# A change to a kernel

A Trainium2 kernel in Tile. Each change is traced through the code before it is run; then its result is given, and at the end why.

## The inputs

From the reference program:

~~~python
D_MODEL = 1024
BATCH = 1
SEQ = 512
DEPTH = 2
N_EVEN = (DEPTH + 1) // 2
N_ODD = DEPTH // 2
EPS = 1e-6
RET_HEADS = 4
RET_DK = 64
RET_DV = 128
RET_CHUNK = 128
ROPE_BASE = 10000.0
SB_HEADS = 8
SB_DH = 64
SB_BLOCK = 128
HG_HEADS = 4
HG_DK = 128
HG_DV = 128
HG_CHUNK = 16
LRU_WIDTH = 512
LRU_BLOCKS = 8
LRU_BW = LRU_WIDTH // LRU_BLOCKS
CONV_W = 4
LRU_C = 8.0
RET_QK = RET_HEADS * RET_DK
RET_V = RET_HEADS * RET_DV
SB_W = SB_HEADS * SB_DH
EVEN_SIZES = (RET_QK, RET_QK, RET_V, RET_V, SB_W, SB_W, SB_W, SB_W)
EVEN_IN = sum(EVEN_SIZES)
EVEN_MIX = RET_V + SB_W
HG_KW = HG_HEADS * HG_DK
HG_VW = HG_HEADS * HG_DV
ODD_SIZES = (HG_KW, HG_KW, HG_VW, HG_VW, LRU_WIDTH, LRU_WIDTH)
ODD_IN = sum(ODD_SIZES)
ODD_MIX = HG_VW + LRU_WIDTH
CHUNK = 64
Q_BLOCK = 128
RMS_EPS = 1e-6
LN_EPS = 1e-5
ROPE_THETA = 500000.0
ROPE_FRACTION = 4
DIFF_HEADS = D_MODEL // 256
DIFF_HEAD_DIM = 64
DIFF_WIDTH = DIFF_HEADS * 2 * DIFF_HEAD_DIM
CONV_CHANNELS = D_MODEL - DIFF_WIDTH
def setup_inputs(seed=0):
    out = dict(first_inputs(seed))
    for name, value in second_inputs(seed + 1).items():
        if name != "x":
            out[name + "_2"] = value
    return out
def setup_inputs(seed=0):
    import zlib
    import numpy as np
    out = dict(_drawn_inputs(seed))
    spreads = {}
    factors = {'lru_b_a': 8.0,
     'lru_b_x': 8.0,
     'l0_mix_pre_2': 2.997,
     'l0_mix_post_2': 4.586,
     'l0_lambda_q1_2': 8.0,
     'l0_lambda_k1_2': 2.816,
     'l0_subln_2': 5.475,
     'l0_dw_b_2': 2.994,
     'l0_conv_ln_g_2': 6.013,
     'l0_conv_ln_b_2': 5.709,
     'l0_ffn_pre_2': 4.205,
     'l0_ffn_post_2': 6.075,
     'l1_mix_pre_2': 5.314,
     'l1_mix_post_2': 24.255,
     'l1_a_re_2': 64.0,
     'l1_a_im_2': 27.192,
     'l1_log_dt_2': 30.0,
     'l1_b_re_2': 39.528,
     'l1_b_im_2': 37.12,
     'l1_c_re_2': 38.24,
     'l1_c_im_2': 37.624,
     'l1_b_glu_2': 64.0,
     'l1_q_norm_2': 8.0,
     'l1_kv_norm_2': 7.259,
     'l1_ffn_pre_2': 15.855,
     'l1_ffn_post_2': 33.86}
    for name, (base, spread) in spreads.items():
        noise = np.random.default_rng([zlib.crc32(name.encode()), seed]).standard_normal(out[name].shape)
        drawn = base * np.exp(spread * noise) if base else spread * noise
        out[name] = __import__('jax').numpy.asarray(drawn.astype(out[name].dtype))
    for name, factor in factors.items():
        out[name] = (out[name] * factor).astype(out[name].dtype)
    return out
~~~

## The kernel

This version passes the check below. Parts that the changes do not touch are left out, as marked.

~~~python
import math
from contextlib import ExitStack
import concourse.bass as bass
import concourse.tile as tile
from concourse import mybir
from concourse._compat import with_exitstack
F32 = mybir.dt.float32
F32R = mybir.dt.float32r
BF16 = mybir.dt.bfloat16
I32 = mybir.dt.int32
AF = mybir.ActivationFunctionType
ALU = mybir.AluOpType
AX = mybir.AxisListType
PSUM = bass.MemoryType.PSUM
P = 128
S = 512
# ... lines 17 to 26 left out
MAGIC = 12582912.0
# ... lines 28 to 42 left out
class Net:
    def __init__(self, ctx, tc, A, out):
        self.tc, self.nc, self.A, self.out = tc, tc.nc, A, out
        pool = lambda name, **k: ctx.enter_context(tc.tile_pool(name=name, **k))
        self.cst_p = pool("cst", bufs=1)
# ... lines 48 to 51 left out
        self.ps = pool("ps", bufs=1, space=PSUM)
        self.d_p = pool("dram", bufs=1, space=bass.MemoryType.DRAM)
# ... lines 54 to 63 left out
        self.ident = self.cst[:, C_ID : C_ID + P]
# ... lines 65 to 72 left out
        self.eps, self.zero, self.one, self.hpi = (self.k[:, i : i + 1] for i in range(4))
# ... lines 74 to 76 left out
    def v(self, name, i=0, n=1):
        o = V_OFF[name] + i
        return self.vec[:, o : o + n]
    def U(self, w=512, dt=F32, name="u"):
        return self.u_p.tile([P, UW], dt, tag="u", name=self.nm(name))[:, :w]
    def A4(self, dt=F32, name="a"):
        return self.a_p.tile([P, 4, 512], dt, tag="a", name=self.nm(name))
    def junk(self, w):
        return self.u_p.tile([P, 1024], BF16, tag="j", bufs=2, name=self.nm("j"))[:, :w]
    def st(self, w=4, name="s"):
        return self.s_p.tile([P, 16], F32, tag="s", name=self.nm(name))[:, :w]
    def bank(self, which, name="ps"):
        return self.ps.tile([P, 512], F32, tag=which, bufs=self.banks[which], name=self.nm(name))
# ... lines 90 to 93 left out
    def lo(self, l, src, h):
# ... lines 95 to 118 left out
    def mm3(self, out, a, b, first, last, hold=None):
# ... lines 120 to 151 left out
        self.nc.scalar.activation(r, ss, AF.Sqrt, bias=self.eps, scale=1.0 / n)
# ... lines 153 to 155 left out
        V = self.nc.vector
# ... lines 157 to 159 left out
        for _ in range(3):
# ... lines 161 to 164 left out
    def tr(self, out, in_):
        self.nc.tensor.transpose(out, in_, self.ident)
    def bcast(self, row, n, after=None, dst=None):
# ... lines 168 to 177 left out
    def prenorm(self, b, pre, after=None):
# ... lines 179 to 185 left out
        for j in range(2):
            xs = self.U(name="xs")
            nc.vector.scalar_tensor_tensor(xs, xb[:, j * 512 : j * 512 + 512], r, pre[j], ALU.mult, ALU.mult)
            pt = self.pb("pt")
# ... lines 190 to 195 left out
    def first(self, pre):
# ... lines 197 to 215 left out
    def load_x(self, after=None, first=None):
# ... lines 217 to 222 left out
    def hold(self, r, after):
        self.tc.add_manual_dep(r.ins, after.ins.name, mybir.DependencyInfo(mybir.DependencyClass.NoSync, mybir.DependencyReason.DATA),
                               reason="keeps its tile free until then")
    def xb(self, b):
        return self.x[b // 2][:, 2 * (b % 2) : 2 * (b % 2) + 2]
    def outp(self, name, order, lhs, post, pre, tail=7, last=False, nbig=4, in_turn=False):
# ... lines 229 to 232 left out
        first = []
# ... lines 234 to 290 left out
    def pair(self, mms):
        rs = [mm() for mm in mms]
# ... lines 293 to 295 left out
    def evac_wt(self, wt, w, tb):
        pt = self.bank("W", "pw")
        for sb in range(tb + 1):
# ... lines 299 to 330 left out
    def gate_mix(self, o, tb, ps, half):
# ... lines 332 to 335 left out
        pt = self.bank("W", "pg")
# ... lines 337 to 342 left out
    def softmax_rows(self, ps, N, chunked=True):
# ... lines 344 to 348 left out
        self.last_e = nc.scalar.activation(e[:, :N], ps[:, :N], AF.Exp, bias=nm[:, 0:1], accum_out=nm[:, 1:2])
        return e, nm[:, 1:2]
    def rope(self, dst, v, tb, nh, half, cols, nsrc=None):
        nc = self.nc
        co, si, ns = cols
        tab = lambda c: self.cst[:, c + tb * half : c + tb * half + half]
# ... lines 355 to 364 left out
    def even1(self):
# ... lines 366 to 375 left out
        def stick(p):
# ... lines 377 to 396 left out
            for sb in range(NB):
                for hh, wt in enumerate(wts):
                    r = slice(64 * hh, 64 * hh + 64)
                    h = 2 * p + hh
                    nc.tensor.matmul(po[r, sb * P :], lhsT=sv[:, sb, h * 64 : h * 64 + 64], rhs=wt[:, sb, sb * P :],
                                     start=sb == 0, stop=sb == 3)
            nc.scalar.copy(osb[:, p], po)
        self.projT("e1t", range(0, 4), keep, halves=True)
        self.projS("e1sv", 512, lambda tb, ps: nc.scalar.copy(sv[:, tb], ps))
# ... lines 406 to 419 left out
        def rqk(tb, ps):
# ... lines 421 to 423 left out
            pt = self.bank("W", "pt")
            for k in range(4):
                self.tr(pt[:, k * P : k * P + P], r[:, k * P : k * P + P])
            nc.scalar.copy(qkT[:, :, tb * P : tb * P + P], pt.rearrange("p (k t) -> p k t", k=4))
# ... lines 428 to 431 left out
        nc.sync.dma_start(dec, self.A["dec"])
        ats = []
        for p in range(2):
            ats += [self.A4(name="at") for _ in range(2)]
            for jb in range(NB):
                N = S - jb * P
                ps = [self.bank("Z", "sc") for _ in range(2)]
                self.pair([lambda r=slice(64 * hh, 64 * hh + 64), z=ps[hh]: nc.tensor.matmul(
# ... lines 440 to 445 left out
        self.projS("e1rv", 512, lambda tb, ps: nc.scalar.copy(rv[:, tb], ps))
# ... lines 447 to 450 left out
    def odd1(self):
        nc = self.nc
        V = nc.vector
        lb = self.cst_p.tile([P, 8], F32, name="lbt")
        self.hold(V.tensor_tensor(lb[:, 0:4], self.v("lb", 0, 4), self.v("lb", 0, 4), ALU.subtract), self.start)
# ... lines 456 to 458 left out
        V.tensor_tensor(lb[:, 0:4], lb[:, 0:4], lb[:, 0:4], ALU.subtract)
        V.tensor_scalar(lb[:, 4:8], lb[:, 0:4], -1.0, 1.0, ALU.mult, ALU.add)
        sp = self.cst_p.tile([P, 24], F32, name="spt")
        c = [sp[:, 4 * i : 4 * i + 4] for i in range(6)]
        lam = self.v("lam", 0, 4)
        self.hold(V.tensor_scalar(c[1], lam, -1.0, None, ALU.mult), self.start)
# ... lines 465 to 475 left out
        self.hold(V.tensor_scalar(c[5], lam, -1.0, 0.0, ALU.mult, ALU.max), self.start)
# ... lines 477 to 482 left out
        nc.sync.dma_start(msk, self.A["msk"])
# ... lines 484 to 486 left out
        def head(i, ps):
            h = i // 2
            if i % 2 == 0:
                f, k = self.U(name="f"), self.U(name="k")
                with self.prio(1000):
                    nc.scalar.activation(f, ps, AF.Sigmoid)
                    nc.scalar.activation(k, ps, AF.Sigmoid, scale=-1.0)
# ... lines 494 to 512 left out
        def start(f, k, q, kq):
            at = self.A4(name="at")
            pd = self.bank("Z", "pd")
# ... lines 516 to 519 left out
            V.tensor_tensor(dg, pd.rearrange("p (c t) -> p c t", c=4), self.ident.unsqueeze(1).to_broadcast([P, 4, P]), ALU.mult)
            return dict(at=at, dgv=dgv, dg=dg, q=q, k=k, tot=f, tots=self.U(511, name="tots"), to=0)
        def level(lev, z):
            at, dgv, dg, q, k, tot = (z[n] for n in ("at", "dgv", "dg", "q", "k", "tot"))
            H = 1 << lev
            nb = S // (2 * H)
            qv = q.rearrange("p (n a x) -> p n a x", a=2, x=H)
            kv = k.rearrange("p (n a x) -> p n a x", a=2, x=H)
            pl = self.bank("Z", "pl")
            if lev < 7:
                for c4 in range(NB):
                    rh = q[:, c4 * P : c4 * P + P].rearrange("p (n a x) -> p n a x", a=2, x=H)[:, :, 1]
                    nc.tensor.matmul(pl[:, c4 * 64 : c4 * 64 + 64].rearrange("p (n x) -> p n x", x=H),
                                     lhsT=k[:, c4 * P : c4 * P + P], rhs=rh, start=True, stop=True)
                V.copy_predicated(dg.rearrange("p c (n a x) -> p c n a x", a=2, x=H)[:, :, :, 1],
                                  mski[:, lev].rearrange("p (n x) -> p n x", x=H).unsqueeze(1).to_broadcast([P, 4, 64 // H, H]),
                                  pl[:, 0:256].rearrange("p (c n x) -> p c n x", c=4, x=H))
            elif lev == 7:
                for n in range(2):
                    nc.tensor.matmul(pl[:, n * P : n * P + P], lhsT=k[:, 2 * n * P : 2 * n * P + P],
                                     rhs=q[:, (2 * n + 1) * P : (2 * n + 2) * P], start=True, stop=True)
                    nc.scalar.copy(dgv[:, 2 * n, 2 * n + 1], pl[:, n * P : n * P + P])
            else:
                for n in range(2):
                    nc.tensor.matmul(pl[:, n * 256 : n * 256 + 256], lhsT=k[:, n * P : n * P + P], rhs=q[:, 256:], start=True, stop=True)
                nc.scalar.copy(at[:, 0:2, 256:], pl.rearrange("p (s t) -> p s t", s=2))
                return
            tv = tot.rearrange("p (n a) -> p n a", a=2)
            bc = lambda a: tv[:, :, a : a + 1].to_broadcast([P, nb, H])
            V.tensor_tensor(qv[:, :, 1], qv[:, :, 1], bc(0), ALU.mult)
            V.tensor_tensor(kv[:, :, 0], kv[:, :, 0], bc(1), ALU.mult)
            z["tot"] = z["tots"][:, z["to"] : z["to"] + nb]
            z["to"] += nb
            V.tensor_tensor(z["tot"], tv[:, :, 0], tv[:, :, 1], ALU.mult)
# ... lines 554 to 556 left out
        hi = self.A4(name="hi")
        self.projS("o1hi", 512, lambda tb, ps: nc.scalar.copy(hi[:, tb], ps))
        ohg = self.A4(name="ohg")
        self.heads([hb[h] for h in range(4)], hi, ohg)
        bd = self.A4(name="bd")
        nc.sync.dma_start(bd[:, 0:2], self.A["bd"])
        xcv, rg, tg, mu = (self.A4(name=n) for n in ("xc", "rg", "tg", "mu"))
        hl = xcv
        def lru(i, ps):
# ... lines 566 to 568 left out
            nc.scalar.copy(xp[:, 3:515], ps)
# ... lines 570 to 573 left out
            pa, px = self.bank("Z", "pa"), self.bank("Z", "px")
            nc.tensor.matmul(pa, lhsT=bd[:, 0, t * P : t * P + P], rhs=xc, start=True, stop=True)
            nc.tensor.matmul(px, lhsT=bd[:, 1, t * P : t * P + P], rhs=xc, start=True, stop=True)
            nc.scalar.activation(r, pa, AF.Sigmoid, bias=self.v("ba", t))
            ig = self.U(name="ig")
            nc.scalar.activation(ig, px, AF.Sigmoid, bias=self.v("bx", t))
# ... lines 580 to 582 left out
        def scan(t):
# ... lines 584 to 587 left out
            V.scalar_tensor_tensor(r, r, 2.0, e, ALU.subtract, ALU.mult)
# ... lines 589 to 597 left out
        at = self.last_gate
        for t, src, f, sc in [(t, rg, AF.Exp, nsp8[:, t : t + 1]) for t in range(4)] + [(t, mu, AF.Sqrt, 1.0) for t in range(4)]:
            with self.prio(1000):
                r = nc.scalar.activation(src[:, t], src[:, t], f, scale=sc)
            self.hold(r, at)
# ... lines 603 to 605 left out
        def lgate(i, ps):
# ... lines 607 to 610 left out
            if t == 0:
                self.hold(r, at)
            V.tensor_tensor(g, g, hl[:, t], ALU.mult)
            self.split(*self.mix(4 + t), g)
        for i in range(12, 16):
            self.projT("o1t", [i], lgate, tags="Z")
        self.order = list(range(8))
    def even2(self):
        nc = self.nc
        V = nc.vector
        lq = self.cst_p.tile([P, 8], F32, name="lqt")
        self.hold(V.tensor_tensor(lq[:, 0:2], self.v("lq", 0, 2), self.v("lq", 2, 2), ALU.mult), self.start)
        ones = self.ones
        pl = self.bank("Z", "plam")
        nc.tensor.matmul(pl[:, 0:2], lhsT=ones, rhs=lq[:, 0:2], start=True, stop=True)
        nc.scalar.activation(lq[:, 2:4], pl[:, 0:2], AF.Exp)
        V.tensor_tensor(lq[:, 4:5], lq[:, 3:4], lq[:, 2:3], ALU.subtract)
        V.tensor_scalar(lq[:, 4:5], lq[:, 4:5], -LAM_INIT, None, ALU.add)
        nlam = lq[:, 4:5]
        self.hold(V.tensor_scalar(lq[:, 5:6], self.v("sub"), 1.0 - LAM_INIT, None, ALU.mult), self.start)
# ... lines 631 to 635 left out
        def shifted(up, t):
            V.memset(up[:, 542:544], 0.0)
            dr = self.d_p.tile([P, UW], F32, name="cvd")
            nc.sync.dma_start(dr, up)
            us = []
            for g in range(4):
# ... lines 642 to 644 left out
                us.append(u)
            dwd = self.A4(name="dwd")[:, 0:2]
            nc.sync.dma_start(dwd, self.A["dwd"])
            cp[t] = us, dwd.rearrange("p a (m g c) -> p (a m) g c", g=4, c=32)
        def conv_pe(t):
            us, dwd = cp[t]
            pc = self.bank("O", "pc")
# ... lines 652 to 656 left out
        def conv(i, ps):
# ... lines 658 to 663 left out
            with self.prio(1000):
                sg = self.U(name="sg")
                nc.scalar.activation(sg, ps, AF.Sigmoid)
# ... lines 667 to 682 left out
        def rqk(which):
            def f(tb, ps):
# ... lines 685 to 688 left out
                pt = self.bank("W", "pt")
                for k in range(4):
                    self.tr(pt[:, k * P : k * P + P], r[:, k * P : k * P + P])
                nc.scalar.copy(qk[which][:, :, tb * P : tb * P + P], pt.rearrange("p (k t) -> p k t", k=4))
# ... lines 693 to 697 left out
        def scores(h):
            wt = self.A4(name="wt")
            for tb in range(NB):
                N = (tb + 1) * P
                es = []
                rr = self.st(2, "rr")
                pss = [self.bank("Z", "sc") for _ in range(2)]
                self.pair([lambda r=slice(64 * c, 64 * c + 64), ps=ps: nc.tensor.matmul(
                    ps[:, :N], lhsT=qk[0][r, h, tb * P : N], rhs=qk[1][r, h, :N], start=True, stop=True) for c, ps in enumerate(pss)])
                for c, ps in enumerate(pss):
                    e, sm = self.softmax_rows(ps, N)
                    self.freed = self.freed or self.last_e
                    V.reciprocal(rr[:, c : c + 1], sm)
                    es.append(e)
                V.tensor_scalar(rr[:, 1:2], rr[:, 1:2], nlam, None, ALU.mult)
                nc.scalar.activation(es[0][:, :N], es[0][:, :N], AF.Copy, scale=rr[:, 0:1])
                V.scalar_tensor_tensor(es[0][:, :N], es[1][:, :N], rr[:, 1:2], es[0][:, :N], ALU.mult, ALU.add)
                self.evac_wt(wt, es[0], tb)
            wts.append(wt)
        on, ss = self.A4(name="on"), self.sums()
        yS = self.A4(name="yS")
        sm, nm, sq = (self.st(4, "ln") for _ in range(3))
        def av_(h):
            self.head(h, wts[h], v, on, ss, "PO"[h % 2])
        def stats():
            for tb in range(NB):
                pt = self.bank("W", "pt")
                for k in range(4):
                    self.tr(pt[:, k * P : k * P + P], ycv[:, k, tb * P : tb * P + P])
                c = slice(tb, tb + 1)
                nc.scalar.activation(yS[:, tb], pt, AF.Copy, accum_out=sm[:, c])
                V.tensor_scalar(nm[:, c], sm[:, c], -1.0 / 512, None, ALU.mult)
                nc.scalar.activation(self.junk(512), yS[:, tb], AF.Square, bias=nm[:, c], accum_out=sq[:, c])
# ... lines 731 to 737 left out
        def silu():
            mix_half(1)
            for k in range(4):
                pt = self.bank("W", "pt")
                for tb in range(NB):
                    self.tr(pt[:, tb * P : tb * P + P], yS[:, tb, k * P : k * P + P])
                m = self.U(name="m")
                nc.scalar.activation(m, pt, AF.Silu, bias=self.v("lnb", k), scale=self.v("lng", k))
                self.split(*self.mix(4 + k), m)
        def heads():
            mix_half(0)
            self.over_rms(on, ss)
            for h in range(4):
                pt = self.bank("W", "pt")
                for tb in range(NB):
                    self.tr(pt[:, tb * P : tb * P + P], on[:, tb, h * P : h * P + P])
                mh, ml = self.mix(h)
                nc.scalar.activation(mh, pt, AF.Copy, scale=sub)
                V.scalar_tensor_tensor(ml, pt, sub, mh.bitcast(F32), ALU.mult, ALU.subtract)
        scores(0)
        self.projS("e2v", 512, lambda tb, ps: nc.scalar.copy(v[:, tb], ps))
# ... lines 759 to 772 left out
    def exp_tiny(self, dst, x, t, n):
        V = self.nc.vector
        k, r, p, s = t
        V.tensor_scalar(r, x, 80.0, -160.0, ALU.min, ALU.max)
        V.tensor_scalar(k, r, 1.4426950408889634, MAGIC, ALU.mult, ALU.add)
        V.tensor_scalar(k, k, MAGIC, None, ALU.subtract)
# ... lines 779 to 784 left out
        for _ in range(2):
            V.tensor_scalar(s, k, 126.0, -126.0, ALU.min, ALU.max)
            V.tensor_tensor(k, k, s, ALU.subtract)
# ... lines 788 to 791 left out
    def s5_setup(self):
        nc = self.nc
        V = nc.vector
        self.s5i = self.cst_p.tile([P, 8], I32, name="s5i")
        sm = self.cst_p.tile([P, 16, 8], F32, name="s5sm")
        lr, li, ldt = self.v("lr", 0, 8), self.v("li", 0, 8), self.v("ldt", 0, 8)
        dt, rho, th, hi, lo, n, are, aim, fre, fim, t0, t1, t2, t3, den, t4 = (sm[:, i] for i in range(16))
        sp = (t0, t1, t2, t3)
        self.rho = rho
        tt = lambda o, a, b, op: V.tensor_tensor(o, a, b, op)
        self.exp_tiny(dt, ldt, sp, 8)
        tt(th, lr, dt, ALU.mult)
        self.exp_tiny(rho, th, sp, 8)
        tt(th, li, dt, ALU.mult)
        c1, c2 = 6.28125, 0.0019350051879882812
        c3 = 2 * math.pi - c1 - c2
        V.tensor_scalar(n, th, 1.0 / (2 * math.pi), MAGIC, ALU.mult, ALU.add)
        V.tensor_scalar(n, n, MAGIC, None, ALU.subtract)
        for c in (c1, c2, c3):
            V.scalar_tensor_tensor(th, n, -c, th, ALU.mult, ALU.add)
        V.tensor_scalar(hi, th, 4096.0 / (2 * math.pi), MAGIC, ALU.mult, ALU.add)
        V.tensor_scalar(hi, hi, MAGIC, 1.0 / 4096, ALU.subtract, ALU.mult)
        for c in (c1, c2, c3):
            V.scalar_tensor_tensor(th, hi, -c, th, ALU.mult, ALU.add)
        V.tensor_scalar(lo, th, 1.0 / (2 * math.pi), None, ALU.mult)
        def sincos(c_dst, s_dst, b, tmp):
            V.tensor_scalar(tmp, b, MAGIC, MAGIC, ALU.add, ALU.subtract)
            V.tensor_tensor(b, b, tmp, ALU.subtract)
            nc.scalar.activation(s_dst, b, AF.Sin, scale=TWO_PI)
            V.tensor_scalar(tmp, b, 0.25, None, ALU.is_gt)
            V.tensor_tensor(b, b, tmp, ALU.subtract)
            nc.scalar.activation(c_dst, b, AF.Sin, bias=self.hpi, scale=TWO_PI)
        tt(t0, hi, lo, ALU.add)
        sincos(are, aim, t0, t1)
        tt(are, are, rho, ALU.mult)
        tt(aim, aim, rho, ALU.mult)
        V.tensor_scalar(are, are, -1.0, None, ALU.add)
        tt(den, lr, lr, ALU.mult)
        tt(t0, li, li, ALU.mult)
        tt(den, den, t0, ALU.add)
        V.reciprocal(den, den)
        for o, a, b, op in ((fre, are, aim, ALU.add), (fim, aim, are, ALU.subtract)):
            tt(t0, a, lr, ALU.mult)
# ... lines 835 to 881 stand in the diff
        V.memset(krT[0][64:], 0.0)
        V.memset(krT[1][:64], 0.0)
        (nw,) = self.bcast(self.A["qkvn"], 384)
        def lat(tb, ps):
            with self.prio(300):
                lat_(tb, ps)
        def lat_(tb, ps):
            ss = self.st(2, "ls")
            nc.scalar.activation(self.junk(256), ps[:, 0:256], AF.Square, accum_out=ss[:, 0:1])
            nc.scalar.activation(self.junk(P), ps[:, 256:384], AF.Square, accum_out=ss[:, 1:2])
            r = self.st(2, "lr")
            nc.scalar.activation(r[:, 0:1], ss[:, 0:1], AF.Sqrt, bias=self.eps, scale=1.0 / 256)
            nc.scalar.activation(r[:, 1:2], ss[:, 1:2], AF.Sqrt, bias=self.eps, scale=1.0 / P)
            V.reciprocal(r, r)
            cn = self.U(name="cn")
            V.scalar_tensor_tensor(cn[:, 0:256], ps[:, 0:256], r[:, 0:1], nw[:, 0:256], ALU.mult, ALU.mult)
            V.scalar_tensor_tensor(cn[:, 256:384], ps[:, 256:384], r[:, 1:2], nw[:, 256:384], ALU.mult, ALU.mult)
            kr = self.U(P, name="kr").rearrange("p (c d) -> p c d", c=2)
            v = ps[:, 384:448].unsqueeze(1)
            self.rope([kr[:, 0:1], kr[:, 1:2]], v, tb, 1, 32, (C_COS, C_SIN, C_NSIN))
            pt = self.bank("W", "pt")
            for k in range(3):
                self.tr(pt[:, k * P : k * P + P], cn[:, k * P : k * P + P])
            self.tr(pt[:, 384:512], kr.rearrange("p c d -> p (c d)"))
            src = pt.rearrange("p (k t) -> p k t", k=4)
            sl = slice(tb * P, tb * P + P)
            nc.scalar.copy(CT[0][:, 0:3, sl], src[:, 0:3])
# ... lines 909 to 923 stand in the diff
                V.tensor_tensor(b, p1, st_, ALU.mult)
                V.tensor_tensor(a, a, b, op)
                V.tensor_tensor_scan(o, rb, a, 0.0, ALU.mult, ALU.add)
            V.tensor_tensor(a, yr, ct_, ALU.mult)
            V.tensor_tensor(b, yi, st_, ALU.mult)
            V.tensor_tensor(a, a, b, ALU.subtract)
# ... lines 930 to 961 stand in the diff
            va = [self.A4(name="va") for _ in range(2)]
            qrT = self.A4(name="qrT")
            h, l = self.wload("o2kv", 0, 768)
            for hd in range(6):
# ... lines 966 to 972 stand in the diff
                for g in range(3):
                    hd = 3 * pc + g
                    ps = self.pb()
                    for k in range(2):
                        self.mm3(ps, (hv[:, k, g], lv[:, k, g]), ct(k), k == 0, k == 1)
                    nc.scalar.activation(qn[hd // 4][:, hd % 4], ps, AF.Copy, scale=MLA_SC)
            h, l = self.wload("o2q", 2, 768)
            hv, lv = (t.rearrange("p (k c) -> p k c", k=2) for t in (h, l))
            for tb in range(NB):
                sl = slice(tb * P, tb * P + P)
                ps = self.pb()
                for k in range(2):
                    self.mm3(ps[:, :384], ct(k, sl), (hv[:, k], lv[:, k]), k == 0, k == 1)
                r = self.U(384, name="r")
                self.rope([r.rearrange("p (h d) -> p h d", d=64)], ps[:, :384].rearrange("p (h d) -> p h d", d=64), tb, 6, 32,
                          (C_COS, C_SIN, C_NSIN))
                pt = self.bank("W", "pt")
                for k in range(3):
                    self.tr(pt[:, k * P : k * P + P], r[:, k * P : k * P + P])
                nc.scalar.activation(qrT[:, 0:3, sl], pt[:, :384].rearrange("p (k t) -> p k t", k=3), AF.Copy, scale=MLA_SC)
            h, l = self.wload("o2kv", 1, 768)
            for tb in range(NB):
                sl = slice(tb * P, tb * P + P)
                for (t, c0, n) in ((va[0], 0, 512), (va[1], 512, 256)):
# ... lines 997 to 1002 stand in the diff
                todo.pop(0)()
        def attn(hd):
            q, k = qn[hd // 4][:, hd % 4], kn[hd // 4][:, hd % 4]
            wt = self.A4(name="wt")
            for tb in (1, 2, 3, 0):
                N = (tb + 1) * P
                ps = self.bank("Z", "sc")
                nc.tensor.matmul(ps[:, :N], lhsT=q[:, tb * P : N], rhs=k[:, :N], start=True, stop=False)
                nc.tensor.matmul(ps[:, :N], lhsT=qrT[:, hd // 2, tb * P : N], rhs=krT[hd % 2][:, :N], start=False, stop=True)
                e, sm = self.softmax_rows(ps, N)
                rr = self.st(1, "rr")
                V.reciprocal(rr, sm)
                nc.scalar.activation(e[:, :N], e[:, :N], AF.Copy, scale=rr)
                flush()
                self.evac_wt(wt, e, tb)
            todo.append(lambda: av2(hd, wt))
        def av2(hd, wt):
            po = self.bank("W", "po")
            vt = va[hd // 4]
            c = slice((hd % 4) * P, (hd % 4) * P + P)
            for sb in range(NB):
                nc.tensor.matmul(po[:, sb * P :], lhsT=vt[:, sb, c], rhs=wt[:, sb, sb * P :], start=sb == 0, stop=sb == 3)
            h, l = self.mix(2 + hd)
            w = self.U(name="mo")
            nc.scalar.copy(w, po)
            nc.scalar.copy(h, w)
            late.append((l, w, h))
        self.new_mix()
# ... lines 1031 to 1047 stand in the diff
        hv, lv = (t.rearrange("p (k c) -> p k c", k=2) for t in (h, l))
        for m in range(2):
            ps = self.pb()
            c = slice(m * P, m * P + P)
# ... lines 1052 to 1058 stand in the diff
    def ffn(self, gu):
        nc = self.nc
        act = [self.A4(name="act") for _ in range(6)]
        cur = {}
        def f(i, ps):
            k = i // 2
            if i % 2 == 0:
                cur[0] = ps
                return
            g = self.U(name="g")
            nc.scalar.activation(g, cur[0], AF.Silu)
            nc.vector.tensor_tensor(act[k // 4][:, k % 4], g, ps, ALU.mult)
        self.projT(gu, range(0, 4), f, halves=True)
# ... lines 1072 to 1085 left out
def net(ctx, tc, A, out, phases="E1 O1 E2 F0 O2 F1"):
    n = Net(ctx, tc, A, out)
# ... lines 1088 to 1090 left out
    n.first(pres[ph[0]])
    if "O2" in ph and "F0" not in ph:
        n.s5_setup()
    for i, p in enumerate(ph):
# ... lines 1095 to 1110 left out
def _tables(np):
# ... lines 1112 to 1114 left out
    def rope(half, theta, o):
        inv = f(theta) ** (-np.arange(half, dtype=f) / f(half))
        ang = (np.arange(S, dtype=f)[:, None] * inv[None, :]).astype(f)
        for tab, at in zip((np.cos(ang), np.sin(ang), -np.sin(ang)), o):
            c[:, at : at + NB * half] = tab.astype(f).reshape(NB, P, half).transpose(1, 0, 2).reshape(P, NB * half)
# ... lines 1120 to 1122 left out
    d = np.arange(S)[None, :] - np.arange(P)[:, None]
# ... lines 1124 to 1126 left out
    for lev in range(7):
        H = 1 << lev
# ... lines 1129 to 1131 left out
def _pack(np, I):
    f = np.float32
    def cols(W, idx):
        return np.concatenate([W[:, a:b] for a, b in idx], axis=1)
    def T(W):
        K, n = W.shape
        return W.reshape(K // P, P, n // P, P).transpose(2, 1, 0, 3).reshape(n // P, P, K)
    def Sg(W, npc):
        K, n = W.shape
        kp = K // P // npc
        return W.reshape(npc, kp, P, n).transpose(0, 2, 1, 3).reshape(npc, P, kp * n)
    def rows(W):
        return W.reshape(-1, P, W.shape[1])
# ... lines 1145 to 1151 left out
    W = I["even_w_in"][0]
    b = {}
    o = 0
    for nme, w in zip(("rq", "rk", "rv", "rg", "sq", "sk", "sv", "sg"), (256, 256, 512, 512, 512, 512, 512, 512)):
        b[nme] = W[:, o : o + w]
# ... lines 1157 to 1162 left out
    W = I["odd_w_in"][0]
    b = {nme: W[:, 512 * i : 512 * i + 512] for i, nme in enumerate(("hq", "hf", "hi", "hg", "lx", "lg"))}
    a["o1t"] = T(np.concatenate([z for p in range(4) for z in (t(b["hf"], p), t(b["hq"], p))] + [b["lx"], b["lg"]], axis=1))
    a["o1hi"], a["o1hg"] = Sg(b["hi"], 4), Sg(b["hg"], 4)
    a["o1out"] = rows(I["odd_w_out"][0])
    bd = np.zeros((P, 2, 4, P), f)
    for j, nme in enumerate(("lru_w_a", "lru_w_x")):
# ... lines 1170 to 1174 left out
    W = I["l0_w_in_2"]
    b = {nme: W[:, 512 * i : 512 * i + 512] for i, nme in enumerate(("q", "k", "v", "a", "g"))}
# ... lines 1177 to 1188 left out
    W = I["l1_w_in_2"]
    a["o2t"] = T(W[:, 0:256])
    a["o2s"] = Sg(W[:, 256:704], 4)
    W = I["l1_w_uq_2"].reshape(2, P, 6, 192)
    nope = W[:, :, :, :P]
    pc = [nope[:, :, 3 * i : 3 * i + 3].transpose(1, 0, 2, 3).reshape(P, 768) for i in range(2)]
    pc.append(W[:, :, :, P:].transpose(1, 0, 2, 3).reshape(P, 768))
    a["o2q"] = np.stack(pc)
    W = I["l1_w_ukv_2"].reshape(P, 6, 2, P)
    a["o2kv"] = np.stack([W[:, :, 0].reshape(P, 768), W[:, :, 1].reshape(P, 768)])
# ... lines 1199 to 1201 left out
    s5 = np.zeros((P, 4, 8, 2, 16), f)
    mats = [I["l1_b_re_2"], I["l1_b_im_2"], I["l1_c_re_2"].transpose(0, 2, 1), I["l1_c_im_2"].transpose(0, 2, 1)]
    for i, m in enumerate(mats):
        m = m.reshape(8, 2, 64, 16)
        for g in range(2):
            s5[64 * g : 64 * g + 64, i, :, g] = m[:, g].transpose(1, 0, 2)
    a["s5bc"] = s5.reshape(P, 4, 8, 32)
# ... lines 1209 to 1223 left out
    st = lambda m: m.reshape(8, P).T
    put("lr", st(I["l1_a_re_2"]))
    put("li", st(I["l1_a_im_2"]))
    put("ldt", st(np.repeat(I["l1_log_dt_2"][:, None], 64, axis=1)))
    put("dsk", ch(I["l1_d_skip_2"].reshape(-1)))
    put("bglu", ch(I["l1_b_glu_2"]))
    a["vec"] = v
    return {k: np.ascontiguousarray(z) for k, z in a.items()}
def kernel(**inputs):
# ... lines 1233 to 1240 left out
    A = {k: nc.dram_tensor(f"in_{k}", v.shape, _mybir.dt.from_np(v.dtype), kind="ExternalInput").ap() for k, v in packed.items()}
    out = nc.dram_tensor("out_dram", (S, D), _mybir.dt.float32, kind="ExternalOutput").ap()
    with _tile.TileContext(nc) as tc:
        net(tc, A, out)
    r = _run(nc, [arrays], core_ids=[0])
    return r.results[0]["out_dram"].reshape(1, S, D)
~~~

## The check

Each version is built for the chip and then run in the instruction-level simulator with its race detector on. The run must end, and the outputs must be finite and agree with the reference within bounds. A version can fail by a data race, a semaphore race, a deadlock, NaN or inf, wrong values, a read of memory that it has not written, or a refusal by the build. The simulator fills memory that was never written with NaN and refuses most reads of bytes that still belong to an earlier tile. Tile gives a tile its slot at its first write; tiles of one tag take their slots in the order in which the code first writes them, while other ready work may be reordered; a deadlock over slots is found when the kernel is built. The race detector takes semaphore waits and drains, with what follows from them, as order. Queue order serves between TensorE's matmuls and transposes, except in the row-tile case below; on another engine it does not order a compute instruction's write after an earlier compute instruction's read, whatever the distance. It also counts as data races, when nothing orders them, two engines on one PSUM bank and 32-partition quadrant, reads included; two matmuls from different row tiles of one tiling mode into one bank and quadrant; and two Pool instructions in which different Q7 cores both read or both write the same 16 partitions, the cores being counted from each operand's start partition. A wait on an engine's compute instruction covers its earlier compute instructions. Most reads of SBUF or PSUM bytes last written under another tensor's name are refused, padding included.

## Change 1, to the kernel above

~~~diff
--- before.py
+++ after.py
@@ -835,47 +835,116 @@
             tt(t1, b, li, ALU.mult)
             tt(o, t0, t1, op)
             tt(o, o, den, ALU.mult)
-        self.s5c = self.cst_p.tile([P, 2, 8, 32], F32, name="s5c")
-        self.hold(nc.sync.dma_start(self.s5c, self.A["s5bc"][:, 2:4]), self.start)
-        V.tensor_scalar(self.s5c[:, 1], self.s5c[:, 1], -1.0, None, ALU.mult)
-        bc = self.U(name="s5b").rearrange("p (r j h) -> p r j h", r=2, j=8)
+        it = self.U(64, name="it")
+        nc.gpsimd.iota(it, [[1, 64]], base=0, channel_multiplier=0, allow_small_or_imprecise_dtypes=True)
+        dp = self.st(16, "dp")
+        V.tensor_scalar(dp[:, 0:8], it[:, 0:8], -1.0, 7.0, ALU.mult, ALU.add)
+        V.tensor_scalar(dp[:, 8:16], it[:, 0:8], 1.0, None, ALU.add)
+        def turns(c_dst, s_dst, steps, n):
+            bc = lambda f: f.unsqueeze(2).to_broadcast([P, 8, n])
+            sb = steps.unsqueeze(1).to_broadcast([P, 8, n])
+            m = self.U(8 * n, name="rm").rearrange("p (j n) -> p j n", j=8)
+            tt(c_dst, sb, bc(hi), ALU.mult)
+            V.tensor_scalar(m, c_dst, MAGIC, MAGIC, ALU.add, ALU.subtract)
+            tt(c_dst, c_dst, m, ALU.subtract)
+            tt(m, sb, bc(lo), ALU.mult)
+            b = self.U(8 * n, name="rb").rearrange("p (j n) -> p j n", j=8)
+            tt(b, m, c_dst, ALU.add)
+            sincos(c_dst, s_dst, b, m)
+        v3 = lambda n, name: self.U(8 * n, name=name).rearrange("p (j n) -> p j n", j=8)
+        pr, pi, mag = v3(16, "pwr"), v3(16, "pwi"), v3(16, "mag")
+        turns(pr, pi, dp, 16)
+        V.memset(mag[:, :, 7:8], 1.0)
+        rho3 = rho.unsqueeze(2)
+        V.tensor_copy(mag[:, :, 8:9], rho3)
+        for d in range(2, 9):
+            tt(mag[:, :, 7 + d : 8 + d], mag[:, :, 6 + d : 7 + d], rho3, ALU.mult)
+        for d in range(1, 8):
+            V.tensor_copy(mag[:, :, 7 - d : 8 - d], mag[:, :, 7 + d : 8 + d])
+        tt(pr, pr, mag, ALU.mult)
+        tt(pi, pi, mag, ALU.mult)
+        bc, cc = (self.U(name=n).rearrange("p (r j h) -> p r j h", r=2, j=8) for n in ("s5b", "s5c"))
         self.hold(nc.sync.dma_start(bc, self.A["s5bc"][:, 0:2]), self.start)
-        self.rot = self.d_p.tile([8, P, 2 * S + 2 * P], F32, name="rot")
+        self.hold(nc.sync.dma_start(cc, self.A["s5bc"][:, 2:4]), self.start)
+        V.tensor_scalar(cc[:, 1], cc[:, 1], -1.0, None, ALU.mult)
         b8 = lambda f: f.unsqueeze(2).to_broadcast([P, 8, 32])
-        w = [self.U(256, name="bb").rearrange("p (j h) -> p j h", j=8) for _ in range(3)]
+        bb = self.U(name="bb").rearrange("p (r j h) -> p r j h", r=2, j=8)
+        w = self.U(256, name="bw").rearrange("p (j h) -> p j h", j=8)
         for ri in range(2):
-            V.tensor_tensor(w[0], bc[:, ri], b8(fre), ALU.mult)
-            V.tensor_tensor(w[1], bc[:, 1 - ri], b8(fim), ALU.mult)
-            V.tensor_tensor(w[2], w[0], w[1], ALU.subtract if ri == 0 else ALU.add)
-            for jj in range(2):
+            tt(bb[:, ri], bc[:, ri], b8(fre), ALU.mult)
+            tt(w, bc[:, 1 - ri], b8(fim), ALU.mult)
+            tt(bb[:, ri], bb[:, ri], w, ALU.subtract if ri == 0 else ALU.add)
+        bn, cn = (self.U(256, name=n).rearrange("p (r j h) -> p r j h", r=2, j=8) for n in ("s5bn", "s5cn"))
+        tt(bn, bb[:, :, :, 0:16], bb[:, :, :, 16:32], ALU.add)
+        tt(cn, cc[:, :, :, 0:16], cc[:, :, :, 16:32], ALU.add)
+        self.s5m = self.d_p.tile([P, 4 * 1024], F32, name="s5m")
+        self.s5r = self.d_p.tile([P, 3 * 512], F32, name="s5r")
+        self.s5k = self.d_p.tile([2 * P, 240], F32, name="s5k")
+        for jj in range(2):
+            js = slice(4 * jj, 4 * jj + 4)
+            rh = lambda f: f[:, js].unsqueeze(2).to_broadcast([P, 4, 8, 16])
+            rp = lambda f, o: f[:, js, o : o + 8].unsqueeze(3).to_broadcast([P, 4, 8, 16])
+            x = self.U(name="mx")
+            x4 = x.rearrange("p (j s h) -> p j s h", j=4, s=8)
+            for ri, (p0, p1, op) in enumerate(((pr, pi, ALU.subtract), (pi, pr, ALU.add))):
+                m = self.U(name="mi")
+                m4 = m.rearrange("p (j s h) -> p j s h", j=4, s=8)
+                tt(m4, rh(bn[:, 0]), rp(p0, 0), ALU.mult)
+                tt(x4, rh(bn[:, 1]), rp(p1, 0), ALU.mult)
+                tt(m, m, x, op)
                 pt = self.bank("W", "pbb")
                 for c in range(4):
-                    self.nc.tensor.matmul(pt[32 * c : 32 * c + 32, 0:P], lhsT=w[2][:, 4 * jj + c], rhs=self.ident, start=True, stop=True)
-                bb = self.U(name="bbz").rearrange("p (c d) -> p c d", c=4)
-                V.memset(bb, 0.0)
-                for c in range(4):
-                    nc.scalar.copy(bb[32 * c : 32 * c + 32, c], pt[32 * c : 32 * c + 32, 0:P])
-                o = 2 * S + ri * P
-                nc.sync.dma_start(self.rot[4 * jj : 4 * jj + 4, :, o : o + P].rearrange("c p d -> p c d"), bb)
-        it = self.U(name="it")
-        nc.gpsimd.iota(it, [[1, S]], base=0, channel_multiplier=0, allow_small_or_imprecise_dtypes=True)
-        for j in range(8):
-            a, b, m = self.U(name="ra"), self.U(name="rb"), self.U(name="rm")
-            V.tensor_scalar(a, it, hi[:, j : j + 1], None, ALU.mult)
-            V.tensor_scalar(m, a, MAGIC, MAGIC, ALU.add, ALU.subtract)
-            V.tensor_tensor(a, a, m, ALU.subtract)
-            V.scalar_tensor_tensor(b, it, lo[:, j : j + 1], a, ALU.mult, ALU.add)
-            c = self.U(name="rc")
-            sincos(c, a, b, m)
-            nc.sync.dma_start(self.rot[j, :, 0:S], c)
-            nc.sync.dma_start(self.rot[j, :, S : 2 * S], a)
+                    self.tr(pt[:, P * c : P * c + P], m[:, P * c : P * c + P])
+                o = self.U(name="mt")
+                nc.scalar.copy(o, pt)
+                nc.sync.dma_start(self.s5m[:, 1024 * ri + 512 * jj : 1024 * ri + 512 * jj + 512], o)
+            go = []
+            for ri, (p0, p1, op) in enumerate(((pr, pi, ALU.add), (pi, pr, ALU.subtract))):
+                g = self.U(name="mg")
+                g4 = g.rearrange("p (j t h) -> p j t h", j=4, t=8)
+                if ri == 0:
+                    tt(g4, rh(cn[:, 0]), rp(pr, 8), ALU.mult)
+                    tt(x4, rh(cn[:, 1]), rp(pi, 8), ALU.mult)
+                    tt(g, g, x, ALU.add)
+                else:
+                    tt(g4, rh(cn[:, 1]), rp(pr, 8), ALU.mult)
+                    tt(x4, rh(cn[:, 0]), rp(pi, 8), ALU.mult)
+                    tt(g, g, x, ALU.subtract)
+                nc.sync.dma_start(self.s5m[:, 2048 + 1024 * ri + 512 * jj : 2048 + 1024 * ri + 512 * jj + 512], g)
+                go.append(g4)
+            pk = self.bank("W", "pk")
+            for c in range(4):
+                for (lo_, hi_, rhs) in ((0, 16, lambda ri: cn[:, ri, 4 * jj + c]),
+                                        (16, 128, lambda ri: go[ri][:, c, 0:7].rearrange("p t h -> p (t h)"))):
+                    for ri in range(2):
+                        nc.tensor.matmul(pk[32 * c : 32 * c + 32, lo_:hi_], lhsT=bb[:, ri, 4 * jj + c], rhs=rhs(ri),
+                                         start=ri == 0, stop=ri == 1)
+            kt = self.U(240, name="kt")
+            V.memset(kt[:, 0:112], 0.0)
+            nc.scalar.copy(kt[:, 112:240], pk[:, 0:P])
+            nc.sync.dma_start(self.s5k[P * jj : P * jj + P], kt)
+        V.tensor_scalar(it, it, 8.0, None, ALU.mult)
+        c64, s64, r64 = (v3(64, n) for n in ("rc", "rs", "rr"))
+        turns(c64, s64, it, 64)
+        V.tensor_copy(r64, mag[:, :, 15:16].to_broadcast([P, 8, 64]))
+        V.memset(r64[:, :, 0:1], 0.0)
+        for i, f in enumerate((c64, s64, r64)):
+            nc.sync.dma_start(self.s5r[:, 512 * i : 512 * i + 512], f.rearrange("p j n -> p (j n)"))
     def odd2(self):
         nc = self.nc
         V = nc.vector
         uT = self.A4(name="uT")
-        yg = self.A4(name="yg")
+        ud = self.d_p.tile([2 * P, 512], F32, name="s5u")
+        yd = self.d_p.tile([2 * P, 512], F32, name="s5y")
+        dv = lambda d: d.rearrange("(g h) (s c) -> h s g c", h=16, s=8)
+        ut = [self.U(name="ut") for _ in range(2)]
+        im, om, tz = (self.A4(name=n) for n in ("s5im", "s5om", "s5tz"))
+        rot = [self.U(name="rot") for _ in range(3)]
         def keep(i, ps):
-            nc.scalar.copy(uT[:, i], ps)
+            nc.scalar.copy(uT[:, i].rearrange("p (s c) -> p c s", s=8), ps.rearrange("p (c s) -> p c s", s=8))
+            nc.sync.dma_start(ud[P * i : P * i + P], uT[:, i])
+            for s in range(8):
+                nc.sync.dma_start(ut[i][16 * s : 16 * s + 16].rearrange("p (g c) -> p g c", c=64), dv(ud)[:, s, 8 * i : 8 * i + 8])
         self.projT("o2t", range(0, 2), keep, halves=True)
         CT = [self.A4(F32R, "cth"), self.A4(F32R, "ctl")]
         krT = [self.U(name="krT") for _ in range(2)]
@@ -909,15 +978,29 @@
             self.lo(CT[1][:, 0:3, sl], src[:, 0:3], CT[0][:, 0:3, sl])
             nc.scalar.copy(krT[0][:64, sl], pt[:64, 384:512])
             nc.scalar.copy(krT[1][64:, sl], pt[64:, 384:512])
-        def s5(j, t):
-            jj, c = j // 4, j % 4
-            tab = self.A4(name="tab").rearrange("p a d -> p (a d)")[:, 0 : 2 * S + 2 * P]
-            nc.sync.dma_start(tab, self.rot[j])
-            ct_, st_ = tab[:, 0:S], tab[:, S : 2 * S]
-            pr, pi = self.bank(t, "bur"), self.bank(t, "bui")
-            for ri, pp in ((0, pr), (1, pi)):
-                nc.tensor.matmul(pp, lhsT=tab[:, 2 * S + ri * P : 2 * S + ri * P + P], rhs=uT[:, jj], start=True, stop=True)
-            rb = self.rho[:, j : j + 1].to_broadcast([P, S])
+        def s5_in(after):
+            nc.sync.dma_start(im, self.s5m[:, 0:2048].rearrange("p (a d) -> p a d", a=4))
+            nc.sync.dma_start(om, self.s5m[:, 2048:4096].rearrange("p (a d) -> p a d", a=4))
+            for i in range(3):
+                nc.sync.dma_start(rot[i], self.s5r[:, 512 * i : 512 * i + 512])
+            kv = self.s5k.rearrange("(g h) d -> h g d", h=16)
+            tv = tz.rearrange("p a d -> p (a d)").rearrange("p (g d) -> p g d", d=P)
+            for s in range(8):
+                nc.sync.dma_start(tv[16 * s : 16 * s + 16], kv[:, :, 112 - 16 * s : 240 - 16 * s])
+            pz = [self.bank("Z", "z") for _ in range(2)]
+            imv = im.rearrange("p a d -> p (a d)").rearrange("p (r j m) -> p r j m", r=2, j=8)
+            first = True
+            for j in range(8):
+                for ri in range(2):
+                    for g in range(2):
+                        n = 2 * j + g
+                        r = nc.tensor.matmul(pz[ri][64 * g : 64 * g + 64, 64 * j : 64 * j + 64], lhsT=imv[:, ri, j, 64 * g : 64 * g + 64],
+                                             rhs=ut[n // 8][:, (n % 8) * 64 : (n % 8) * 64 + 64], start=True, stop=True)
+                        if first:
+                            self.hold(r, after)
+                            first = False
+            ct_, st_, rb = rot
+            pr, pi = pz
             yr, yi, a, b = (self.U(name=n) for n in ("yr", "yi", "sa", "sb"))
             for o, p0, p1, op in ((yr, pr, pi, ALU.add), (yi, pi, pr, ALU.subtract)):
                 V.tensor_tensor(a, p0, ct_, ALU.mult)
@@ -930,32 +1013,29 @@
             V.tensor_tensor(yr, yr, st_, ALU.mult)
             V.tensor_tensor(yi, yi, ct_, ALU.mult)
             V.tensor_tensor(yi, yr, yi, ALU.add)
-            return a, yi
-        py = {}
-        def s5_out(j, xr, xi):
-            jj, c = j // 4, j % 4
-            if c == 0:
-                py[jj] = self.bank("O", "py")
-            rs = slice(32 * c, 32 * c + 32)
-            nc.tensor.matmul(py[jj][rs], lhsT=self.s5c[:, 0, j], rhs=xr, start=True, stop=False)
-            nc.tensor.matmul(py[jj][rs], lhsT=self.s5c[:, 1, j], rhs=xi, start=False, stop=True)
-            if c == 3:
-                y = yg[:, jj]
-                V.scalar_tensor_tensor(y, uT[:, jj], self.v("dsk", jj), py[jj], ALU.mult, ALU.add)
-        st = []
-        def s5_step(n, t):
-            for _ in range(n):
-                if self.s5n < 8:
-                    st.append((self.s5n, *s5(self.s5n, t)))
-                    self.s5n += 1
-                if len(st) > 1 or self.s5n == 8 and st:
-                    s5_out(*st.pop(0))
-        self.s5n = 0
-        s5_step(1, "Z")
+            return [f.rearrange("p (j c) -> p j c", c=64) for f in (a, yi)]
+        ys = {}
+        def s5_out(jj, x):
+            py = self.bank("P", "py")
+            omv = om.rearrange("p a d -> p (a d)").rearrange("p (r j m) -> p r j m", r=2, j=8)
+            tv = tz.rearrange("p a d -> p (a d)").rearrange("p (g d) -> p g d", d=P)
+            for n in range(8 * jj, 8 * jj + 8):
+                j, g = n // 2, slice(64 * (n % 2), 64 * (n % 2) + 64)
+                o = (n % 8) * 64
+                nc.tensor.matmul(py[:, o : o + 64], lhsT=tv[:, n], rhs=ut[jj][:, o : o + 64], start=True, stop=False)
+                for ri in range(2):
+                    nc.tensor.matmul(py[:, o + 1 : o + 64], lhsT=omv[g, ri, j], rhs=x[ri][g, j, 0:63], start=False, stop=ri == 1)
+            yo = self.U(name="yo")
+            nc.scalar.copy(yo, py)
+            for s in range(8):
+                nc.sync.dma_start(dv(yd)[:, s, 8 * jj : 8 * jj + 8], yo[16 * s : 16 * s + 16].rearrange("p (g c) -> p g c", c=64))
+            y = self.U(name="yt")
+            nc.sync.dma_start(y, yd[P * jj : P * jj + P])
+            V.scalar_tensor_tensor(y, uT[:, jj], self.v("dsk", jj), y, ALU.mult, ALU.add)
+            ys[jj] = y
         self.projS("o2s", 448, lat)
         def ct(k, sl=slice(0, 512)):
             return CT[0][:, k, sl], CT[1][:, k, sl]
-        s5_step(2, "Z")
         with self.prio(300):
             kn = [self.A4(name="kn") for _ in range(2)]
             qn = [self.A4(name="qn") for _ in range(2)]
@@ -966,7 +1046,7 @@
                 ps = self.pb()
                 c = slice(hd * P, hd * P + P)
                 self.mm3(ps, (h[:, c], l[:, c]), ct(2), True, True)
-                nc.scalar.copy(kn[hd // 4][:, hd % 4], ps)
+                kept = nc.scalar.copy(kn[hd // 4][:, hd % 4], ps)
             for pc in range(2):
                 h, l = self.wload("o2q", pc, 768)
                 hv, lv = (t.rearrange("p (k h c) -> p k h c", k=2, h=3) for t in (h, l))
@@ -997,6 +1077,7 @@
                     ps = self.pb()
                     self.mm3(ps[:, :n], ct(2, sl), (h[:, c0 : c0 + n], l[:, c0 : c0 + n]), True, True)
                     nc.scalar.copy(t[:, tb, :n], ps[:, :n])
+        xs = s5_in(kept)
         todo = []
         def flush():
             while todo:
@@ -1031,17 +1112,20 @@
         late = []
         for hd in range(6):
             attn(hd)
-            s5_step(1, "P")
+            if hd in (1, 2):
+                s5_out(hd - 1, xs)
             if hd >= 2:
                 self.lo(*late.pop(0))
+            if hd == 4:
+                gelu_after = self.last_e
         flush()
-        s5_step(8, "P")
         while late:
             self.lo(*late.pop(0))
         zs = self.A4(F32R, "zs")
+        yg = self.A4(name="yg")
         for k in range(2):
-            r = nc.scalar.activation(yg[:, k], yg[:, k], AF.Gelu_apprx_tanh)
-            self.hold(r, self.last_e)
+            r = nc.scalar.activation(yg[:, k].rearrange("p (c s) -> p c s", s=8), ys[k].rearrange("p (s c) -> p c s", s=8), AF.Gelu_apprx_tanh)
+            self.hold(r, gelu_after)
         for k in range(2):
             self.split(zs[:, k], zs[:, 2 + k], yg[:, k])
         h, l = self.wload("o2glu", 0, 512)
@@ -1052,7 +1136,8 @@
             for k in range(2):
                 self.mm3(ps, (hv[:, k, c], lv[:, k, c]), (zs[:, k], zs[:, 2 + k]), k == 0, k == 1)
             g = self.U(name="g")
-            nc.scalar.activation(g, ps, AF.Sigmoid, bias=self.v("bglu", m))
+            r = nc.scalar.activation(g, ps, AF.Sigmoid, bias=self.v("bglu", m))
+            self.hold(r, self.last_e)
             V.tensor_tensor(g, g, yg[:, m], ALU.mult)
             self.split(*self.mix(m), g)
         self.order = [2, 3, 4, 5, 6, 7, 0, 1]
~~~

### Trace

1. Hunks in order.
- `s5_setup`: `s5c` and `rot` go. New "u" tiles `it`, `pr`, `pi`, `mag`, `bc`, `cc`, `bb`, `w`, `bn`, `cn`, `x`, `m`, `b`, `o`, `g`, `kt`, `c64`, `s64`, `r64`; "s" tile `dp`; DRAM `s5m` [128,4096], `s5r` [128,1536], `s5k` [256,240]; "W" banks `pbb`, `pk`.
- Head of `odd2`: DRAM `ud`, `yd`; "u" tiles `ut`×2, `rot`×3; "a" tiles `im`, `om`, `tz`; `keep` permutes `uT` and moves it through `ud`.
- `s5` becomes `s5_in`: loads, 32 matmuls into two "Z" banks `pz`, one scan pass.
- `s5_out`: one "P" bank `py`, 24 matmuls, a round trip through `yd`; `s5_step` goes.
- `kept` names the last `kn` copy; `xs = s5_in(kept)`.
- Head loop: `s5_out` at hd 1 and 2; `yg` is created later; Gelu is held on `gelu_after`.
- The Sigmoid is held on `last_e`.

2. Powers. `dp[0:8]` is 7..0 and `dp[8:16]` is 1..8. Is every column of `mag` written? Column 7 by the memset, 8 by the copy, 9..15 by d=2..8, and 6..0 by d=1..7 from columns 8..14. All 16 are written, and column s holds rho^(7−s), matching `dp`. In the second `turns`, steps reach 8·63=504. `hi` is a multiple of 1/4096 of size at most 0.5, so the product stays below 2^24 units and is exact.

3. Input matrices. `m4`, `x4`, `rh` and `rp` are [128,4,8,16]: three free dims, SBUF, both inputs from partition 0. `bn` adds the halves 0:16 and 16:32, of which `_pack` leaves one zero per partition. ri=0 gives Br·pr − Bi·pi and ri=1 gives Br·pi + Bi·pr. The DMA offsets 1024·ri+512·jj are 0, 1024, 512, 1536, and 2048 more for `g`. All 4096 columns of `s5m` are written before `s5_in` reads them.

4. `pk`. Do two groups clash over written-bits? For c=0, columns 0:16 take start then stop, and columns 16:128 then take start then stop. The second start clears bits of a finished group only, and data stays. c=1..3 use quadrants 1..3. All have K=128, so these are column tiles of one row tile. The rhs widths 16 and 7·16=112 match the outputs. With `cn[:,1]` = −Ci, `go[0]` = Re(C·a^d) and `go[1]` = −Im(C·a^d), so the sum is Re(C·a^d·B). `kt` is filled by the memset 0:112 and the copy 112:240.

5. Layouts. `uT[p, i, 64s+c] = ps[p, 8c+s]`. For i=0, `dv(ud)[:, s, 0:8]` reads rows 0..127, and for i=1 it reads rows 128..255, each just written. s=0..7 fill all 128 partitions of `ut[i]`. For `tz`, s=0 reads `kv` columns 112:240 and s=7 reads 0:128, so column 16t+h carries lag t−s, and zero when t<s. Sixteen groups of 128 fill the 2048 columns. Rows of `s5k` are 128jj+32c+16g+h, which is group 8jj+2c+g, equal to n=2j+g. The indices agree.

6. `pz`. j=0 writes columns 0:64 and j=7 writes 448:512; g selects partitions 0:64 or 64:128. `imv` and `ut` span 128 partitions, so again there is one row tile, and each matmul is its own group. Both banks are fully written and only VectorE reads them, one PSUM input per instruction. `r64[:, :, 0:1]` = 0 restarts the scan at each j, and the other columns hold `mag[15]` = rho^8. `even2` also holds two "Z" banks at once, but the size of `banks["Z"]` is left out.

7. `py`, values. For n=0, o=0: `tv[:,0]` starts columns 0:64, and two matmuls add onto 1:64, where the bits were just set. For n=7, o=448. Each start follows a finished group. Chunk c gets the state of chunk c−1 times C·a^(t+1), since `rp(pr, 8)` holds powers 1..8. Columns of `y` are in (s c) order like `uT`, and the Gelu views undo it. The arithmetic holds.

8. `py`, row tiles. `g = slice(64 * (n % 2), 64 * (n % 2) + 64)` slices both `omv[g, ri, j]` and `x[ri][g, j, 0:63]`. The order for jj=0 is:
- n=0: full K=128, then two K=64 matmuls on rows 0:64 into `py[:, 1:64]`.
- n=1: full, then two K=64 matmuls on rows 64:128 into `py[:, 65:128]`.
- n=7: rows 64:128 into 449:512, after n=6 on rows 0:64.

Each has M=128, so each writes all four quadrants of the single bank from `self.bank("P", "py")`. The Trainium skill, "TensorE: Matmul & The Clock Gate", takes the row position from the operands' start partition, so these are two row tiles of one 64-row mode. The Trainium skill, "PSUM — Partial Sum Buffer", says different row tiles may not use one bank at once, that software must synchronise them, and that disjoint columns do not help.

9. Does anything order n=0's pair before n=1's pair? Tile gives two TensorE writes queue order only, and the check rejects queue order across row tiles. There is no `hold`, no `pair` with separate banks and no drain. TensorE's operand waits here are for `om`, `tz`, `ut` and `xs`, none of which depends on a `py` matmul, and `nc.scalar.copy(yo, py)` comes only after n=7. The one thing between them is the full-array `tv[:, n]` matmul. Whether a matmul of another mode counts as order between two row tiles, the Trainium skill does not say; it is neither a semaphore wait nor a drain. By the stated rule the pair is a race. The removed `s5_out` used K=128 with column tiles only, so the access is new.

10. Remaining places. `yd` rows 128jj.. are written by eight DMAs and then read by one, and Tile draws that dependency. The holds point backward in code order: `kept` before `s5_in`, head 4's Exp before the Gelu, head 5's before the Sigmoid, so they form no cycle alone. Slots: the setup keeps about eleven "u" tiles live (`it`, `pr`, `pi`, `mag`, `bb`, `bn`, `cn`, `x`, two `g`, `kt`). In `odd2`, `im`, `om` and `tz` are first written after `va`, when the `CT` readers are already issued. The pool depths are left out, so no deadlock can be shown. The removed blocks carried only Tile's own waits.

11. Weighing. Values, written-bits, coverage and operands close in steps 2 to 7. A slot deadlock would come first, at the build, but the printed lines do not show one. The unguarded access is the alternation of row tiles in `py`, present on every schedule from n=0 to n=1 in the first `s5_out`. The doubt is the full-array matmul between them, which the detector may accept as a separator; in that case the version should pass. The forecast is a PSUM bank race at hd=1.

Verdict before the run: it fails with a data race (chance of passing: 37 in 100).

### Result

The version failed with a data race.

~~~text
PsumBankConflict: PSUM bank conflict (core 0): PE WRITE(py1704_9855) and the earlier PE WRITE(py1704_9855) both use PSUM bank 0, partitions 0-31, and nothing orders them: the earlier instruction is PE instruction #5563 and engine PE is only synchronized with PE instructions through #5556. PSUM collision: two Tensor Engine matmuls from different row tiles (stationary operands at SBUF partitions 0 and 64, tiling mode 64x128) write the same PSUM bank quadrant (partitions 0-127 and 0-127) without ordering. The PE array runs different row tiles of one tiling mode concurrently; on trn2 this is NRT error 1004 (PSUM_COLLISION) at 4 or more fp32 columns per matmul and silently wrong sums at 1-2 columns.
Prior Instruction I-9858 :  PE Matmult out=[dt.float32@py1704_9855_set+1:[[512, 128], [1, 63]]] in=[dt.float32@yi1653_9700_set:[[544, 64], [1, 63]], dt.float32@s5om1518_9038_set+1024:[[2048, 64], [1, 128]]] start_tensor_calc=False stop_tensor_calc=True tile_size=(64, 128) tile_position=(0, 0) 
Current Instruction I-9860 :  PE Matmult out=[dt.float32@py1704_9855_set+65:[[512, 128], [1, 63]]] in=[dt.float32@sa1654_9701_set+34816:[[544, 64], [1, 63]], dt.float32@s5om1518_9038_set+131072:[[2048, 64], [1, 128]]] start_tensor_calc=False stop_tensor_calc=False tile_size=(64, 128) tile_position=(64, 0) 
~~~

## Trying a fix

Steps 8 and 9 found this fault. I-9858 is the `omv` matmul of n=0, at partition 0 and columns 1:64; I-9860 is that of n=1, at partition 64 and columns 65:128. The full-array matmul between them orders nothing for the race detector. Each row tile needs its own bank.

~~~diff
--- before.py
+++ after.py
@@ -1017,5 +1017,5 @@
         ys = {}
         def s5_out(jj, x):
-            py = self.bank("P", "py")
+            py = [self.bank("P", "py") for _ in range(2)]
             omv = om.rearrange("p a d -> p (a d)").rearrange("p (r j m) -> p r j m", r=2, j=8)
             tv = tz.rearrange("p a d -> p (a d)").rearrange("p (g d) -> p g d", d=P)
@@ -1023,9 +1023,11 @@
                 j, g = n // 2, slice(64 * (n % 2), 64 * (n % 2) + 64)
                 o = (n % 8) * 64
-                nc.tensor.matmul(py[:, o : o + 64], lhsT=tv[:, n], rhs=ut[jj][:, o : o + 64], start=True, stop=False)
+                nc.tensor.matmul(py[n % 2][:, o : o + 64], lhsT=tv[:, n], rhs=ut[jj][:, o : o + 64], start=True, stop=False)
                 for ri in range(2):
-                    nc.tensor.matmul(py[:, o + 1 : o + 64], lhsT=omv[g, ri, j], rhs=x[ri][g, j, 0:63], start=False, stop=ri == 1)
+                    nc.tensor.matmul(py[n % 2][:, o + 1 : o + 64], lhsT=omv[g, ri, j], rhs=x[ri][g, j, 0:63], start=False, stop=ri == 1)
             yo = self.U(name="yo")
-            nc.scalar.copy(yo, py)
+            for i in range(2):
+                half = lambda f: f.rearrange("p (n a c) -> p n a c", a=2, c=64)[:, :, i]
+                nc.scalar.copy(half(yo), half(py[i]))
             for s in range(8):
                 nc.sync.dma_start(dv(yd)[:, s, 8 * jj : 8 * jj + 8], yo[16 * s : 16 * s + 16].rearrange("p (g c) -> p g c", c=64))
~~~

Even n now use row tile 0 in one bank and odd n row tile 64 in the other, each with its own full-array start. The two copies read only the four written 64-column blocks of each bank and fill all 512 columns of `yo`. The removed `s5` held two "P" banks in the same loop, so two likely fit. What remains is a fault hidden behind this one, in the `yd` round trip or the Gelu and Sigmoid tail. Chance of passing: 81 in 100.

The patched version passed the check.

The patch cures the fault: each `py` bank now takes one row tile beside its full-array matmuls, and the check bears out the values and the `yd`, Gelu and Sigmoid tail; the patched version was not run on a chip. It gives up a second "P" bank and splits the copy in two. "Each row tile needs its own bank" is too strong: full-height operands with zeroed halves, or a wait between the tiles, would also satisfy the rule. That two "P" banks fit was a guess at left-out depths, which the build bore out.

## Why change 1 failed

The rule stands in the message: different row tiles of one tiling mode must not write one bank and quadrant without ordering. The removed `s5_out` was protected by K=128 operands, which made column tiles only. The message gives error 1004 at four or more columns per matmul, and these write 63. Whether the full-array matmul between them prevents the overlap on a chip was not run.

The trace in hindsight. Steps 8 and 9 decided the case and hold: the first located the two row tiles, the second found no wait or drain between them. The first result settles the doubt of steps 9 and 11: the detector does not take the `tv[:, n]` matmul as a separator. It also settles steps 6 and 10, which rested on left-out bank and pool depths: the build found no slot deadlock. That run stopped at the race; the patched version passed, which bears out the values of steps 2 to 7 within the check's bounds. Step 2 is wrong in one formula: rho^(7−s) holds for columns 0 to 7 of `mag` only, and columns 8 to 15 hold rho^(s−7), which also matches `dp`. No second fault showed.

To carry over. Where a change slices a matmul's `lhsT` and `rhs` to start at different partitions, check whether two such row tiles of one tiling mode write one PSUM bank and quadrant with no wait or drain between them, even at disjoint columns. A full-array matmul issued between them does not count as order for the race detector.
